# A change to a kernel

A Trainium2 kernel in Tile. Each change is traced through the code before it is run; then its result is given, and at the end why.

## The inputs

From the reference program:

~~~python
D_MODEL = 1024
BATCH = 1
SEQ = 256
DEPTH = 2
N_META = 16
HG_HEADS = 8
HG_DK = 128
HG_DV = D_MODEL // HG_HEADS
HG_DIM_K = HG_HEADS * HG_DK
HG_DIM_V = HG_HEADS * HG_DV
CHUNK = 16
PAD_FRONT = (-N_META) % CHUNK
CONV_DIM = D_MODEL
CONV_WIDTH = 31
D_FF = 2816
N_EXPERTS = 8
TOP_K = 2
D_FF_EXPERT = 3584
N_DENSE = (DEPTH + 1) // 2
N_MOE = DEPTH // 2
DN_ALPHA = (2 * DEPTH) ** 0.25
DN_BETA = (8 * DEPTH) ** -0.25
LN_EPS = 1e-5
RMS_EPS = 1e-6
OFF_Q = 0
OFF_F = OFF_Q + HG_DIM_K
OFF_I = OFF_F + HG_DIM_K
OFF_OG = OFF_I + HG_DIM_V
OFF_CV = OFF_OG + HG_DIM_V
OFF_CG = OFF_CV + CONV_DIM
OFF_GA = OFF_CG + CONV_DIM
OFF_GB = OFF_GA + D_MODEL
IN_COLS = OFF_GB + D_MODEL
kernel_name = "hgrn2_conformer_gated_moe_deepnorm"
~~~

The reference program's inputs, by name, type and shape:

~~~text
x: float32 [1, 256, 1024]
meta_tokens: float32 [16, 1024]
ln_in_g: float32 [1024]
ln_in_b: float32 [1024]
w_in: float32 [2, 1024, 8192]
lower_bounds: float32 [2, 1024]
hg_norm_g: float32 [2, 1024]
w_hg_out: float32 [2, 1024, 1024]
conv_w: float32 [2, 31, 1024]
conv_b: float32 [2, 1024]
conv_ln_g: float32 [2, 1024]
conv_ln_b: float32 [2, 1024]
w_conv_out: float32 [2, 1024, 1024]
w_out: float32 [2, 1024, 1024]
ln1_g: float32 [2, 1024]
ln1_b: float32 [2, 1024]
ffn_w_gate: float32 [1, 1024, 2816]
ffn_w_up: float32 [1, 1024, 2816]
ffn_w_down: float32 [1, 2816, 1024]
moe_router: float32 [1, 1024, 8]
moe_w_gate: float32 [1, 8, 1024, 3584]
moe_w_up: float32 [1, 8, 1024, 3584]
moe_w_down: float32 [1, 8, 3584, 1024]
ln2_g: float32 [2, 1024]
ln2_b: float32 [2, 1024]
~~~

## The kernel

This version passes the check below. Parts that the changes do not touch are left out, as marked.

~~~python
from contextlib import ExitStack
import concourse.bass as bass
import concourse.tile as tile
from concourse import mybir
from concourse.masks import make_identity
F32 = mybir.dt.float32
F32R = mybir.dt.float32r
I32 = mybir.dt.int32
U8 = mybir.dt.uint8
AF = mybir.ActivationFunctionType
ALU = mybir.AluOpType
AX = mybir.AxisListType
PSUM = bass.MemoryType.PSUM
P = 128
D = 1024
KB = D // P
NM = 16
S = 256
T = NM + S
NH = 8
TAPS = 31
PADL = TAPS - 1
FF = 2816
NE = 8
FFE = 3584
ALPHA = 4.0 ** 0.25
LN_EPS = 1e-5
RMS_EPS = 1e-6
G = FFE // 512
# ... lines 30 to 38 stand in the diff
PIECES = DENSE + 8 * 12 * G
MID = 3
# ... lines 41 to 49 stand in the diff
        "ln1_g", "ln1_b", "ln2_g", "ln2_b"]
def f32(ap):
    return ap.bitcast(F32)
class Halves:
    def __init__(self, tiles):
        self.t = tiles
    def blk(self, b, lo=0, hi=None):
        t = self.t[b // 4]
        return t[:, b % 4, lo:t.shape[2] if hi is None else hi]
class Priced:
    def __init__(self, eng, owner):
        self.eng, self.owner = eng, owner
# ... lines 62 to 80 left out
    def activation(self, out, in_, func, **k):
        self.need(func)
        return self.eng.activation(out, in_, func, **k)
class Trunk:
    def __init__(self, ctx, tc, I, out):
        self.ctx, self.tc, self.nc, self.I, self.out = ctx, tc, tc.nc, I, out
# ... lines 87 to 90 left out
        self.hs = pool("halves", 17)
# ... lines 92 to 102 left out
        self.A = Tables(self.nc.scalar)
    def name(self, s="t"):
        self.n += 1
        return f"{s}{self.n}"
    def half(self, n, dt=F32, nm="hs", k=4):
        return self.hs.tile([P, k, n], dt, tag="hs", name=self.name(nm))
    def wide(self, n):
        return self.hs.tile([P, 4, n], F32, tag="wide", name=self.name("wide"), bufs=2)
    def halves(self, n, dt=F32, nm="hs"):
        return Halves([self.half(n, dt, nm), self.half(n, dt, nm)])
    def tmp(self, shape, dt=F32):
        return self.tp.tile(shape, dt, tag="tmp", name=self.name("tmp"))
    def mm(self, shape=(P, 512)):
        return self.ps.tile(list(shape), F32, tag="mm", name=self.name("mm"))
    def ca(self, shape=(P, 512)):
        return self.pc.tile(list(shape), F32, tag="ca", name=self.name("ca"))
    def st(self, shape=(P, 512)):
        return self.pst.tile(list(shape), F32, tag="st", name=self.name("st"))
    def warm(self, n):
        ps = self.ca((P, P))
        for _ in range(n):
# ... lines 124 to 126 left out
    def pump(self):
        for _ in range(1 if self.fill else 2):
            if self.stream:
                try:
                    next(self.stream[0])
                except StopIteration:
                    self.stream.pop(0)
        self.t_dve = max(self.t_dve, self.t_pe - 6.0)
        while self.fill and self.t_dve < self.t_pe - 2.0:
            try:
                next(self.fill[0])
            except StopIteration:
                self.fill.pop(0)
    def drain(self):
        while self.stream:
            try:
                next(self.stream[0])
            except StopIteration:
                self.stream.pop(0)
    def finish_fill(self):
        while self.fill:
            try:
                next(self.fill[0])
            except StopIteration:
                self.fill.pop(0)
# ... lines 152 to 155 left out
    def split_half(self, hi, lo, src):
        self.A.activation(hi, src, AF.Copy, scale=0.5)
        self.V.scalar_tensor_tensor(lo, src, 0.5, f32(hi), op0=ALU.mult, op1=ALU.subtract)
    def split(self, hi, lo, src, eng=None):
        self.A.activation(hi, src, AF.Copy)
        (eng or self.V).tensor_tensor(lo, src, f32(hi), op=ALU.subtract)
    def plan(self):
        I = self.I
# ... lines 164 to 169 left out
        def both(*units):
            for a in range(0, D, 4 * P):
                for w, c0 in units:
                    piece(w, a, a + 4 * P, c0)
        def layer(l):
            wi = I["w_in"][l]
            mat = {n: (wi, i * D) for i, n in enumerate(["Q", "F", "I", "OG", "CV", "CG", "GA", "GB"])}
# ... lines 177 to 182 left out
            while order:
                if order[0] in (("CG", 0), ("CO", 0)):
                    both(at(*order.pop(0)), at(*order.pop(0)))
                else:
                    w, c = at(*order.pop(0))
                    rows(w, 0, D, c)
# ... lines 189 to 191 left out
        for j in range(1, FF // CW):
            rows(gate, 0, D, j * CW)
            rows(up, 0, D, j * CW)
# ... lines 195 to 198 left out
        self.units, self.plain = u, set()
        self.add_units(self.moe_seq([0], LANES), LANES)
# ... lines 201 to 203 left out
        self.held, self.done = {"raw": [], "whi": [], "wlo": [], "hs": [], "four": []}, 0
    def load_ahead(self, upto):
        while len(self.loaded) < min(upto, len(self.units)):
# ... lines 207 to 211 left out
            if where == "four":
                t = self.four(F32)
            else:
                pool = {"raw": self.rawp, "hs": self.hs}.get(where, self.wp)
                t = pool.tile([P, GR], F32, tag=where, name=self.name("raw"))
# ... lines 217 to 220 left out
    def place(self, i):
        live = {w: sum(j >= (self.done if j in self.plain else len(self.ready)) for j in x) for w, x in self.held.items()}
        if i in self.plain:
            for where, n in EXTRA.items():
                if i < END and live[where] < n and (where == "hs" or self.mp):
# ... lines 226 to 233 left out
    def splits(self, end):
        return sum(i not in self.plain for i in range(self.done, end)) if self.plain else 0
    def prep(self, upto):
        while len(self.ready) < min(upto, len(self.units)):
# ... lines 238 to 244 left out
            if i in self.plain:
                self.ready.append([t[:, :m].rearrange("p (k n) -> p k n", k=k)])
                continue
            if i >= self.used and self.splits(i) + max(sum(j >= self.done for j in self.held[x]) for x in ("whi", "wlo")) >= SPLIT:
# ... lines 249 to 274 left out
    def add_units(self, seq, plain=()):
        for item in seq:
            new = self.moe_units([item], plain)
            if item[1] in plain:
                self.plain.update(range(len(self.units), len(self.units) + len(new)))
            self.units += new
    def gemm(self, x, lo, n, evac, psums=None, start=True, stop=True, kmap=None, kouter=False, before=None):
# ... lines 282 to 285 left out
        ps = psums or [self.mm((P, n)) for _ in range(2)]
        its = [(i, c) for i in range(k) for c in range(2)] if kouter else [(i, c) for c in range(2) for i in range(k)]
        for j, (i, c) in enumerate(its):
# ... lines 289 to 292 left out
            first, last = start and i == 0, stop and i == k - 1
            nc.tensor.matmul(ps[c], w[i][0][:, a], xh, start=first, stop=False)
            nc.tensor.matmul(ps[c], w[i][0][:, a], xl, start=False, stop=False)
            nc.tensor.matmul(ps[c], w[i][1][:, a], xh, start=False, stop=last)
# ... lines 297 to 305 left out
    def gemm_both(self, x, n, evacs, other, before=None):
        nc = self.nc
        ps = [[f((P, n)) for _ in range(2)] for f in (self.mm, other)]
        for i in range(KB):
            if i % 4 == 0:
                w = [self.take(1) for _ in range(2)]
# ... lines 312 to 314 left out
            for part, y in ORD:
                for u in range(2):
                    for c in range(2):
                        first, last = i == 0 and (part, y) == ORD[0], i == KB - 1 and (part, y) == ORD[2]
                        nc.tensor.matmul(ps[u][c], w[u][i % 4][part][:, c * P:(c + 1) * P], (xh, xl)[y], start=first, stop=last)
# ... lines 320 to 328 left out
    def consts(self):
        nc, cp, I = self.nc, self.cp, self.I
# ... lines 331 to 333 left out
        nc.vector.memset(self.ones, 1.0 / D)
# ... lines 335 to 337 left out
    def level_bits(self):
        nc, cp = self.nc, self.cp
        a, b = [self.tmp([P, P], I32) for _ in range(2)]
        nc.gpsimd.iota(a, pattern=[[1, P]], base=0, channel_multiplier=0)
        nc.gpsimd.iota(b, pattern=[[0, P]], base=0, channel_multiplier=1)
        x = self.tmp([P, P])
# ... lines 344 to 348 left out
    def level_masks(self):
# ... lines 350 to 353 left out
        for h in (1, 2, 4, 8, 16):
            if h == 4:
                yield
            f = self.tmp([P, P])
# ... lines 358 to 360 left out
    def params(self):
        nc, cp, I = self.nc, self.cp, self.I
        first = self.tmp([2 * KB, P])
        for i, nm in enumerate(("ln_in_g", "ln_in_b")):
            nc.scalar.dma_start(first[i * KB:(i + 1) * KB], I[nm].rearrange("(b p) -> b p", p=P))
        raw = self.hs.tile([P, 5, P], F32, tag="hs", name="params")
# ... lines 367 to 386 left out
        def late():
# ... lines 388 to 390 left out
            for l, t in enumerate(taps):
# ... lines 392 to 394 left out
                self.A.activation(self.cw[l].rearrange("p j b -> p (j b)"), pt[:, :248], AF.Copy, scale=0.5)
# ... lines 396 to 400 left out
    def lower_bound(self):
# ... lines 402 to 404 left out
        t = self.tmp([P, 6, 8])
# ... lines 406 to 437 left out
    def load_tokens(self):
        nc, I = self.nc, self.I
        x, m = I["x"][0], I["meta_tokens"]
        self.xt = []
        for a, k in ((256, 16), (0, 128), (128, 128)):
            t = self.hs.tile([P, D], F32, tag="hs", name=self.name("xt"))
# ... lines 444 to 449 left out
    def input_norm(self, first):
        nc = self.nc
        (last, _, k), (t0, _, _), (t1, _, _) = self.xt
        mv = self.tok_mean(last, k)
# ... lines 454 to 459 left out
        self.A.activation(t0, t0, AF.Identity, scale=rs0, bias=nm)
        rs1 = self.rstd_col(mv1, P)
        nc.vector.tensor_scalar(last[:k], last[:k], mv[:k, 0:1], rs[:k], op0=ALU.subtract, op1=ALU.mult)
        nc.vector.tensor_scalar(t1, t1, mv1[:, 0:1], rs1, op0=ALU.subtract, op1=ALU.mult)
        self.prep(1)
        pt = self.st()
        nc.tensor.transpose(pt[:, :2 * KB], first, self.ident[:2 * KB, :2 * KB])
        gb = self.tmp([P, 2 * KB])
# ... lines 468 to 470 left out
        def block(b):
            if b == KB:
                late.pop()()
                return
            pt = self.ca((P, T))
            for t, a, k in self.xt:
                nc.tensor.transpose(pt[:, a:a + k], t[:k, b * P:(b + 1) * P], self.ident[:k, :k])
            f = self.tmp([P, T])
            g, c = gb[:, b:b + 1], gb[:, KB + b:KB + b + 1]
            nc.vector.tensor_scalar(f, pt, g, c, op0=ALU.mult, op1=ALU.add)
            self.A.activation(hi.blk(b), f, AF.Copy)
            if late:
                late.pop()()
            late.append(lambda: self.V.tensor_tensor(lo.blk(b), f, f32(hi.blk(b)), op=ALU.subtract))
        return (hi, lo), block
    def norm_sums(self, s, r, first, eng=None):
        nc = self.nc
        s1, s2 = s
        if first:
            self.A.activation(s1, r, AF.Copy)
            self.A.activation(s2, r, AF.Square)
        else:
            q = self.tmp(list(r.shape))
# ... lines 494 to 500 left out
    def rstd(self, mu, e2, n):
        v = self.tmp([P, n])
# ... lines 503 to 506 left out
        self.A.activation(v, v, AF.Ln, bias=self.eps[:, 0:1])
        self.A.activation(rs, v, AF.Exp, scale=-0.5)
# ... lines 509 to 515 left out
    def post_norm(self, r, s, g, b):
# ... lines 517 to 519 left out
        q = self.tmp([P, T])
# ... lines 521 to 527 left out
        v = self.tmp([P, T])
# ... lines 529 to 536 left out
        self.A.activation(v, v, AF.Ln, bias=self.eps[:, 0:1])
        self.A.activation(rs, v, AF.Exp, scale=-0.5)
# ... lines 539 to 541 left out
        for i in range(KB):
            t = self.tmp([P, T])
            c = self.col(b, i)
            self.V.scalar_tensor_tensor(t, r.blk(i), self.col(g, i), rs, op0=ALU.mult, op1=ALU.mult)
            if i % 2:
                self.A.activation(t, t, AF.Identity, bias=c)
                self.A.activation(hi.blk(i), t, AF.Copy)
# ... lines 549 to 555 left out
            if low and (i % 2 or i + ahead < KB):
                low.pop()()
        return hi, lo
    def residual(self, r, h, i):
        self.A.activation(r.blk(i), f32(h[0].blk(i)), AF.Copy, scale=ALPHA)
# ... lines 561 to 566 left out
    def conv(self, l, u, ready, s, t0, n, out):
        nc = self.nc
        cw = self.cw[l]
        for j in range(4):
# ... lines 571 to 573 left out
            acc = [self.st((P, n)) for _ in range(2)]
# ... lines 575 to 589 left out
        for _ in range(2):
# ... lines 591 to 597 left out
        ys = [u.blk(b, 0, n) for b in range(KB)]
        for y in ys:
            self.V.tensor_tensor(y, y, mu, op=ALU.subtract)
            yield
        for y in ys:
            self.V.tensor_tensor(y, y, rs, op=ALU.mult)
            yield
        for b, y in enumerate(ys):
            self.A.activation(y, y, AF.Silu, scale=self.col("conv_ln_g", b, l), bias=self.col("conv_ln_b", b, l))
            self.split(hi.blk(b), lo.blk(b), y, nc.gpsimd)
    def forget(self, l, j, f, k):
        def evac(i, ps):
            ff, kk = f[:, (2 * j + i) % 4, :], k[:, (2 * j + i) % 4, :]
            self.A.activation(ff, ps, AF.Sigmoid)
            self.A.activation(kk, ps, AF.Sigmoid, scale=-1.0)
            if l:
                lb, om = self.lb[:, 2 * j + i:2 * j + i + 1], self.omlb[:, 2 * j + i:2 * j + i + 1]
                self.A.activation(ff, ff, AF.Identity, scale=om, bias=lb)
                self.A.activation(kk, kk, AF.Copy, scale=om)
        return evac
    def values(self, i, ps, j):
        nc = self.nc
        a = (2 * j + i) % 4
        self.A.activation(self.vals[i], ps[:, :S], AF.Copy)
        self.A.activation(self.tail[:, a, :], ps[:, S:T], AF.Copy)
        def turn():
            pt = self.ca()
            for b in range(2):
                nc.tensor.transpose(pt[:, b * P:(b + 1) * P], self.vals[i][:, b * P:(b + 1) * P], self.ident)
            self.A.activation(self.v[:, :, 2 * j + i, :], pt[:, :S].rearrange("p (b v) -> p b v", b=2), AF.Copy)
            if a == 3:
                self.pend.append(turn_tail)
        def turn_tail():
            pt = self.ca((P, P))[:4 * NM]
            nc.tensor.transpose(pt, self.tail.rearrange("p a t -> p (a t)"), self.ident)
            self.A.activation(self.vt[:, j // 2, :], pt, AF.Copy)
        self.pend.append(turn)
    def attention(self, hf, f, k, q):
# ... lines 636 to 643 left out
        def products(h, r=1):
            b = banks[h, r] = []
            p = self.ca()
# ... lines 647 to 656 left out
            if h <= 8:
                d = self.ca((P, 2 * NM))[:4 * NM]
# ... lines 659 to 661 left out
        def keep(h, r=1):
            m, n = self.masks.get(h if r else 0), P - h if h >= 8 else P
            if h >= 32:
                for d, dst in zip(banks.pop((h, r)), (a0, a1)):
                    for s in range(0, P, 2 * h):
                        t = s // 2
                        self.A.activation(dst[s:s + h, :, s + h:s + 2 * h], d[s:s + h, :, t:t + h], AF.Copy)
                return
            for d, dst in zip(banks.pop((h, r)), (a0[:n, :, 0:P], a1[:n, :, 0:P], a2)):
# ... lines 671 to 676 left out
        def join(h):
# ... lines 678 to 683 left out
            last = lambda x: x[:, :, h - 1:h] if h <= 8 else x[:, :, :, h - 1:h]
            (fl, fr), (kl, _), (_, qr) = parts(f), parts(k), parts(q)
            fl, fr = last(fl), last(fr)
# ... lines 687 to 694 left out
        def products_128():
            p = banks[P] = self.ca((P, 4, P))
# ... lines 697 to 699 left out
        def products_256():
            p = banks[S] = self.ca((P, 2, 4, NM))
# ... lines 702 to 705 left out
        def keep_256():
            p = banks.pop(S)
            self.A.activation(a0[:, :, S:T], p[:, 0], AF.Copy)
            self.A.activation(a1[:, :, P:P + NM], p[:, 1], AF.Copy)
        hs = (1, 2, 4, 8, 16, 32, 64)
# ... lines 711 to 719 left out
        steps += [(lambda h=h: join(h // 2), lambda h=h: products(h), lambda h=h: keep(h)) for h in hs[2:]]
        steps += [(lambda: join(P // 2), products_128, lambda: self.A.activation(a0[:, :, P:S], banks.pop(P), AF.Copy)),
# ... lines 722 to 732 left out
    def heads(self, l, sog, o, t0, n):
# ... lines 734 to 736 left out
        for hd in range(NH + 1):
            if prev:
                ph, pp, sq = prev
                ms = self.ca((P, n))
                nc.tensor.matmul(ms, self.ones, sq, start=True, stop=True)
            cur = None
            if hd < NH:
                p = self.ca((P, T))
# ... lines 745 to 749 left out
            if prev:
                rs = self.tmp([P, n])
                self.A.activation(rs, ms, AF.Ln, bias=self.eps[:, 1:2], scale=float(D // P))
                self.A.activation(rs, rs, AF.Exp, scale=-0.5)
                f = self.tmp([P, n])
# ... lines 755 to 758 left out
            if cur:
                sq = self.tmp([P, n])
                self.A.activation(sq, cur[1][:, t0:T], AF.Square)
                prev = (*cur, sq)
            for _ in range(2 if cur else 1):
                yield
    def mixer(self, l, h, before=None, residual=None):
# ... lines 766 to 769 left out
        u = Halves([self.wide(T + PADL) for _ in range(2)])
# ... lines 771 to 776 left out
        sg = {}
        def gate(i, ps, j):
            sg[j, i] = self.tmp([P, T])
            self.A.activation(sg[j, i], ps, AF.Tanh, scale=0.5)
        def value(i, ps, j):
            V.scalar_tensor_tensor(u.blk(2 * j + i, PADL, T + PADL), sg.pop((j, i)), 1.0, ps, op0=ALU.add, op1=ALU.mult)
# ... lines 783 to 786 left out
        def pair(j):
            evacs = [lambda i, ps, f=f: f(i, ps, j) for f in (gate, value)]
            if j == 0:
                self.gemm_both(h, T, evacs, self.ca, before)
# ... lines 791 to 833 left out
        ge = to(ga, AF.Copy)
# ... lines 835 to 841 left out
        def merge(i, ps, j):
            b = 2 * j + i
            f = self.tmp([P, n])
# ... lines 845 to 853 left out
    def out_proj0(self, h, mx):
        r, s = Halves([self.wide(T) for _ in range(2)]), self.new_sums(T)
# ... lines 856 to 861 left out
    def ffn(self, h):
        nc, V = self.nc, self.V
        nb = FF // P
        gh = [self.half(T, F32R, "f_hi") for _ in range((nb + 3) // 4)]
        gl = [self.half(T, F32R, "f_lo") for _ in range((nb + 3) // 4)]
        hid = Halves(gh), Halves(gl)
        gs = {}
        def gate(i, ps, j):
            gs[j, i] = self.tmp([P, T])
            self.A.activation(gs[j, i], ps, AF.Silu)
        def up(i, ps, j):
            f = self.tmp([P, T])
            b = 2 * j + i
            V.tensor_tensor(f, gs.pop((j, i)), ps, op=ALU.mult)
            self.split(hid[0].blk(b), hid[1].blk(b), f)
        for j in range(FF // CW):
            evacs = [lambda i, ps, f=f, j=j: f(i, ps, j) for f in (gate, up)]
            if j == 0:
                self.gemm_both(h, T, evacs, self.ca)
# ... lines 881 to 884 left out
        r, s = Halves([self.wide(T) for _ in range(2)]), self.new_sums(T)
        for c in range(4):
# ... lines 887 to 889 left out
            for a, b in ((0, 8), (8, 16), (16, 22)):
                ps = self.gemm(hid, 0, T, (lambda i, ps, c=c: self.add_to(r, ps, 2 * c + i, s)) if b == 22 else None, psums=ps,
# ... lines 892 to 894 left out
    def bcast_rows(self, *names):
        nc = self.nc
        self.gb = {}
        for nm in names:
            t = self.four(F32)
            nc.gpsimd.dma_start(t, self.I[nm][1:2, :].to_broadcast([P, D]))
            self.gb[nm] = t
    def spread_rows(self, *names):
        nc = self.nc
        self.gb = {}
        rows = self.tmp([2 * len(names), D // 2])
        for i, nm in enumerate(names):
            self.gb[nm] = self.four(F32)
            nc.sync.dma_start(rows[2 * i:2 * i + 2], self.I[nm][1].rearrange("(c n) -> c n", c=2))
        def part(r, dst):
            ps = self.ca((P, 512))
            one = self.ident[:2 * len(names), r:r + 1].to_broadcast([2 * len(names), P])
            nc.tensor.matmul(ps, one, rows, start=True, stop=True)
            self.pend.append(lambda: self.A.activation(dst, ps, AF.Copy))
        self.tasks += [lambda r=2 * i + c, dst=self.gb[nm][:, c * 512:(c + 1) * 512]: part(r, dst)
                       for i, nm in enumerate(names) for c in range(2)]
    def router_weights(self):
        nc, cp = self.nc, self.cp
        self.rw = cp.tile([P, 2, KB, NE], F32, name="rw")
        g1 = [self.cols[:, self.colix[nm] + KB:self.colix[nm] + 2 * KB] for nm in ("ln1_g", "ln1_b")]
        for i in range(2):
            self.V.tensor_tensor(self.rw[:, i], self.rt, g1[i][:, :, None].to_broadcast([P, KB, NE]), op=ALU.mult)
        part = cp.tile([P, 2, NE], F32, name="rwp")
        for i in range(2):
            self.V.tensor_reduce(part[:, i], self.rw[:, i].rearrange("p k e -> p e k"), axis=AX.X, op=ALU.add)
        self.rsum = cp.tile([P, 2, NE], F32, name="rws")
        def total():
            ps = self.ca((P, 2, NE))
            nc.tensor.matmul(ps, self.ones, part, start=True, stop=True)
            self.A.activation(self.rsum, ps, AF.Copy, scale=float(D))
        return total
    def residual_tok(self, h, res):
        nc = self.nc
        res += [self.hs.tile([P, D], F32, tag="wide", name=self.name("res"), bufs=2) for _ in range(2)]
        for b in range(KB):
            f = self.tmp([P, S])
            nc.vector.tensor_tensor(f, f32(h[0].blk(b, NM, T)), f32(h[1].blk(b, NM, T)), op=ALU.add)
            yield
            pt = self.ca()
            for tt in range(2):
                nc.tensor.transpose(pt[:, tt * P:(tt + 1) * P], f[:, tt * P:(tt + 1) * P], self.ident)
            for tt in range(2):
                self.A.activation(res[tt][:, b * P:(b + 1) * P], pt[:, tt * P:(tt + 1) * P], AF.Copy, scale=ALPHA)
    def out_proj1(self, mx, res):
        nc = self.nc
        st = self.cp.tile([P, 2, 4, 6], F32, name="st1")
        lt = [self.st((P, NE)) for _ in range(2)]
        self.logit = self.cp.tile([P, 2, NE], F32, name="logit")
        def logits(j):
            pt = self.ca((P, 2, 2, P))
# ... lines 950 to 953 left out
            t = self.tmp([P, 2, S])
            self.A.activation(t, pt.rearrange("p i t n -> p i (t n)"), AF.Copy)
# ... lines 956 to 962 left out
        for j in range(4):
            w = self.take(2)
            ps = [self.mm((P, CW)) for _ in range(2)]
# ... lines 966 to 974 left out
            for tt in range(2):
# ... lines 976 to 985 left out
                elif late:
                    late.pop()()
# ... lines 988 to 994 left out
        self.A.activation(rs, rs, AF.Exp, scale=-0.5)
# ... lines 996 to 999 left out
        w, z = slice(0, CUT), slice(CUT, D)
# ... lines 1001 to 1007 left out
        centre(1, slice(0, D))
# ... lines 1009 to 1016 left out
        self.affine = [lambda: scale(1, slice(0, D)), lambda: (centre(0, z), scale(0, z))]
        return res
    def moe_consts(self):
        nc, cp, I = self.nc, self.cp, self.I
# ... lines 1021 to 1023 left out
        t = self.tmp([P, P])
# ... lines 1025 to 1029 left out
        self.tie = cp.tile([P, NE, NE], F32, name="tie")
        nc.gpsimd.memset(self.tie, 1.0)
        nc.gpsimd.affine_select(out=self.tie, in_=self.tie, compare_op=ALU.is_ge, fill=0.0, base=-1,
                                pattern=[[1, NE], [-1, NE]], channel_multiplier=0)
        self.rt = cp.tile([P, KB, NE], F32, name="rt")
        nc.gpsimd.dma_start(self.rt, I["moe_router"][0].rearrange("(k p) e -> p k e", p=P))
    def rank(self, out, x):
        v = self.nc.vector
        n = x.shape[1]
        sh = [P, n, NE, NE]
        gt, eq = self.tmp(sh), self.tmp(sh)
# ... lines 1041 to 1046 left out
    def route(self):
# ... lines 1048 to 1050 left out
        lg, rk, sel = self.logit, small("rk", [P, 2, NE]), small("sel", [P, 2, NE], F32R)
        self.rank(rk, lg)
        v.tensor_scalar(sel, rk, 1.5, None, op0=ALU.is_lt)
        nt, pp = self.st((P, 1, NE)), self.ca((P, 2, NE))
# ... lines 1055 to 1061 left out
        key, self.key = small("key", [P, 2, NE]), small("keyp", [P, 2, NE])
        v.scalar_tensor_tensor(key, pp, 1.0, f32(sel), op0=ALU.add, op1=ALU.mult)
        v.tensor_scalar(key, key, -1.0, None, op0=ALU.add)
        cnt = small("cnt", [P, 1, NE])
        at = small("at", [P, NE, NE])
        def sorted_by_count(out, x):
            n = x.shape[1]
            t = self.tmp([P, n, NE, NE])
            v.tensor_tensor(t, at[:, None].to_broadcast([P, n, NE, NE]), x[:, :, None, :].to_broadcast([P, n, NE, NE]),
                            op=ALU.mult)
            v.tensor_reduce(out, t, axis=AX.X, op=ALU.add)
        by, er = small("by", [P, 1, NE]), small("er", [P, 1, NE])
        ei, n = small("ei", [P, 2, NE]), small("ein", [P, 2, NE], I32)
# ... lines 1075 to 1080 left out
        def experts():
            v.tensor_tensor(at, er.to_broadcast([P, NE, NE]), self.iota[:, :NE, None].to_broadcast([P, NE, NE]), op=ALU.is_equal)
            sorted_by_count(ei[:, 0:1], self.iota[:, None, :NE])
            sorted_by_count(ei[:, 1:2], cnt)
            v.tensor_copy(n, ei)
        order = [ranks, experts, lambda: sorted_by_count(self.key, key), lambda: self.overflow(ei[:, 1])]
        exps, rest = self.gates(lg, f32(sel), sorted_by_count)
        self.exps, self.late = exps, [*order, rest]
        return key[:, :, FIRST:FIRST + 1]
    def overflow(self, count):
        v = self.nc.vector
        t = self.tmp([P, 5])
        self.over = self.cp.tile([P, 1], I32, name="over")
        for j, (p, cap) in enumerate(((0, SLIM), (1, FULL), (2, CAP), (4, SLIM), (5, THIN))):
# ... lines 1095 to 1098 left out
    def gates(self, lg, sel, sorted_by_count):
        nc, v = self.nc, self.nc.vector
        small = lambda nm, sh: self.cp.tile(sh, F32, name=nm)
        mx, ex, sm = small("mx", [P, 2]), small("ex", [P, 2, NE]), small("sm", [P, 2])
        self.gate = small("gatep", [P, 2, NE])
        def exps():
            v.tensor_reduce(mx, lg, axis=AX.X, op=ALU.max)
            v.tensor_tensor(ex, lg, mx[:, :, None].to_broadcast([P, 2, NE]), op=ALU.subtract)
            self.A.activation(ex, ex, AF.Exp)
            self.A.need(AF.Silu)
        def rest():
            v.tensor_tensor(ex, ex, sel, op=ALU.mult)
            v.tensor_reduce(sm, ex, axis=AX.X, op=ALU.add)
            v.reciprocal(sm, sm)
            v.tensor_tensor(ex, ex, sm[:, :, None].to_broadcast([P, 2, NE]), op=ALU.mult)
            sorted_by_count(self.gate, ex)
        return exps, rest
    def expert_of(self, p):
        if p == 0:
            return FIRST
        if p not in self.expert:
            self.expert[p] = self.nc.values_load(self.index[0:1, p:p + 1], engines=[mybir.EngineType.SP],
                                                 min_val=0, max_val=NE - 1)
# ... lines 1122 to 1128 stand in the diff
            e = self.expert_of(p)
            e = bass.ds(e, 1) if p else slice(e, e + 1)
            if kind == "d":
                r = c + h * P
                src = I["moe_w_down"][0, e, r:r + P, :]
            else:
                k = GR // n
                src = I["moe_w_gate" if kind == "g" else "moe_w_up"][0, e, k * h * P:k * (h + 1) * P, c:c + n]
            return src.rearrange("e (k p) n -> p (e k) n", p=P)
        units = []
        for kind, p, g in seq:
            c, n = self.groups(p, p in plain)[g]
# ... lines 1141 to 1147 stand in the diff
            items = []
            for g in range(n):
                items += [("g", p, g), ("u", p, g)]
                if g:
                    items.append(("d", p, g - 1))
            items.append(("d", p, n - 1))
            for i, item in enumerate(items):
                seq.append(item)
                for _ in range(int(SIDES[p][i]) if p in SIDES and plain else 0):
                    seq.append(extra.pop(0))
        return seq
    def one_hot(self, ps, key, width):
        n = len(ps)
        oh = self.mp.tile([P, 2, n, width], F32R, tag="oh", name=self.name("oh"), bufs=3)
        parts = [(0, FULL, 0), (FULL, width, CAP)] if width > CAP else [(0, width, 0)]
        for tt in range(2):
            for a, b, c in parts:
                sh = [P, n, b - a]
                self.nc.vector.tensor_tensor(oh[:, tt, :, a:b], self.iota[:, None, c:c + b - a].to_broadcast(sh),
                                             key[:, tt, ps[0]:ps[-1] + 1, None].to_broadcast(sh), op=ALU.is_equal)
        return oh
    def gather_slim(self, ps, key):
        nc = self.nc
        n = len(ps)
        per = min(KB, D // (n * SLIM))
        xs, box = {}, {"left": KB}
        def slice_(kk):
            def f():
                j = 2 * kk // per
                if j not in xs:
                    xs[j] = self.hs.tile([P, per, n, SLIM], F32, tag="hs", name=self.name("xg"))
                oh = box["oh"]
                pt = self.ca((P, 2, n, SLIM))
                for i in range(2):
                    k = 2 * kk + i
                    for part in range(2):
                        for tt in range(2):
                            nc.tensor.matmul(pt[:, i], self.parts[part][tt][:, k * P:(k + 1) * P], oh[:, tt],
                                             start=part == tt == 0, stop=part == tt == 1)
                def evac():
                    box["left"] -= 2
                    dst = xs[j][:, 2 * kk % per:2 * kk % per + 2]
                    if kk % 2:
                        self.A.activation(dst, pt, AF.Copy)
# ... lines 1192 to 1195 left out
        for i, p in enumerate(ps):
            self.x[p] = [lambda k, i=i, n=SLOTS[p]: xs[k // per][:, k % per, i, :n], box, i]
        self.tasks += [lambda: box.update(oh=self.one_hot(ps, key, SLIM))] + [slice_(kk) for kk in range(KB // 2)]
    def gather(self, ps, key, width, now=False):
        nc = self.nc
        n = len(ps) * width
        per = D // width
        xs, box = {}, {"left": KB}
        def tiles():
            box["oh"] = self.one_hot(ps, key, width)
            for p in ps:
                for part in range(2):
                    for j in range(KB // per):
                        xs[p, part, j] = self.hs.tile([P, per, width], F32R, tag="hs", name=self.name("xg"))
        def slice_(kk, part):
            def f():
                src, oh = self.parts[part], box["oh"]
                pt = self.ca((P, 2, len(ps), width))
                for i in range(2):
                    k = 2 * kk + i
                    for tt in range(2):
                        nc.tensor.matmul(pt[:, i], src[tt][:, k * P:(k + 1) * P], oh[:, tt], start=tt == 0, stop=tt == 1)
                def evac():
                    box["left"] -= 1
                    for i, p in enumerate(ps):
                        dst = xs[p, part, 2 * kk // per][:, 2 * kk % per:2 * kk % per + 2, :]
                        if part:
                            self.A.activation(dst, pt[:, :, i], AF.Copy)
                        else:
                            nc.vector.tensor_copy(dst, pt[:, :, i])
                self.pend.append(evac)
                if now:
                    self.flush()
            return f
        for i, p in enumerate(ps):
            self.x[p] = [[lambda k, part=part, p=p: xs[p, part, k // per][:, k % per, :] for part in range(2)], box, i]
        todo = [tiles] + [slice_(kk, part) for part in range(2) for kk in range(4)]
        if now:
            for f in todo:
                f()
        else:
            self.tasks += todo
    def gather_first(self, ht, key):
        nc = self.nc
        oh, x = self.one_hot([0], key, SLIM), self.hs.tile([P, KB, SLIM], F32, tag="hs", name=self.name("xg"))
        self.affine[1]()
        for kk in range(KB // 2):
            pt = self.ca((P, 2, SLIM))
            for i in range(2):
                k = 2 * kk + i
                for tt in (1, 0):
                    nc.tensor.matmul(pt[:, i], ht[tt][:, k * P:(k + 1) * P], f32(oh[:, tt, 0]), start=tt == 1, stop=tt == 0)
            dst = x[:, 2 * kk:2 * kk + 2]
            if kk % 2:
                self.A.activation(dst, pt, AF.Copy)
            else:
                nc.vector.tensor_copy(dst, pt)
        self.x[0] = [lambda k: x[:, k, :], {"left": 0, "oh": oh}, 0]
# ... lines 1254 to 1267 stand in the diff
                        for tt in range(2):
                            nc.tensor.matmul(pt[:, i], self.parts[part][tt][:, k * P:(k + 1) * P], oh[:, tt, 0],
                                             start=part == tt == 0, stop=part == tt == 1)
# ... lines 1271 to 1278 stand in the diff
            self.x[q] = [lambda k, q=q: xs[q][:, k, :], box, 0]
        self.tasks += [tiles] + [slice_(kk) for kk in range(4)]
    def moe_item(self, kind, p, g):
        nc = self.nc
        if kind == "d":
            if g == 0:
                self.y[p] = [[self.st((P, 512)) for _ in range(2)]]
            while (p, g) not in self.hid:
                self.flush()
                self.second()
            f, y = self.hid.pop((p, g)), self.y[p][0]
        else:
            x, bank = self.x[p][0], self.mm((P, 512))
        near = kind == "d" and p != NE - 1 and g == G - 2
        for h in range(4):
            w = self.take(1)
            if kind == "d":
                whi, wlo = w[0]
                for c in range(2):
# ... lines 1298 to 1300 left out
                    nc.tensor.matmul(y[c], f[0][:, h], wlo[:, cc], start=False, stop=h == 3 and g == G - 1)
# ... lines 1302 to 1307 left out
            if h in ((0, 2) if near else (1,)):
                self.flush()
            if near and h == 1:
                self.second()
            self.done = self.used
            self.prep(self.used + SPLIT - 1)
        if kind == "g":
            self.pend.append(lambda: self.silu(p, g, bank))
        elif kind == "u":
            self.pend.append(lambda: self.times(p, g, bank))
        elif g == G - 1:
            self.pend.append(lambda: self.finish(p))
    def plain_item(self, kind, p, g):
        nc = self.nc
        groups = self.groups(p, True)
        n = groups[g][1]
# ... lines 1324 to 1330 stand in the diff
            while any((q, g) not in self.hid for q, *_ in lanes):
# ... lines 1332 to 1339 stand in the diff
                    m = len(tile)
                    for c in range(2):
                        for i in range(h, h + most):
                            nc.tensor.matmul(y[c][tile[i % m], :], f(i), w[i - h][:, 0, c * 512:(c + 1) * 512],
                                             start=begin and i < m, stop=end and i >= n // P - m)
                if near or h == 0:
                    self.flush()
                if near and h == 0:
# ... lines 1348 to 1354 stand in the diff
            return
        banks = [self.mm((P, 512)) for _ in lanes]
        for h in range(n // P):
            w = self.take_plain()
            b = w.shape[1]
            for (q, _, tile), bank in zip(lanes, banks):
                m = n // len(tile)
                for i in range(b):
                    k = b * h + i
                    for j, t in enumerate(tile):
                        nc.tensor.matmul(bank[t, :m], self.x[q][0](k), w[:, i, j * m:(j + 1) * m], start=k == 0, stop=k == KB - 1)
            if h == n // P // 2 - 1:
                self.flush()
            self.done = self.used
            self.prep(self.used + SPLIT - 1)
        for (q, _, tile), d in zip(lanes, banks):
            f = self.silu if kind == "g" else self.times
# ... lines 1372 to 1379 stand in the diff
                    self.A.activation(w, y[c], AF.Copy)
# ... lines 1381 to 1387 stand in the diff
        self.A.activation(t, bank, AF.Silu)
        self.sg[p] = t
    def lane_tmp(self, p, plain):
# ... lines 1391 to 1397 stand in the diff
    def four(self, dt):
        return self.mp.tile([P, D], dt, tag="four", name=self.name("four"), bufs=6)
    def times(self, p, g, bank, plain=False):
        nc = self.nc
        m = bank.shape[1] // P
        f = self.lane_tmp(p, plain)[:, :m * P]
        nc.vector.tensor_tensor(f, self.sg.pop(p), bank, op=ALU.mult)
        def turn():
            pt = self.ca((P, m, P))
            for i in range(m):
                nc.tensor.transpose(pt[:, i, :], f[:, i * P:(i + 1) * P], self.ident)
            def split():
                fs = self.hs.tile([P, 2, 4, P], F32R, tag="hs", name=self.name("fs"))
                fh, fl = fs[:, 0], fs[:, 1]
# ... lines 1412 to 1418 stand in the diff
            self.pend.append(copy if plain else split)
        self.pend2.append(turn)
    def turned(self, p, oh, i, m, keep=False):
        x = f32(oh[:, :, i])
        box = []
        if oh.shape[3] == SLIM:
            n = SLOTS[p]
            t = self.tmp([P, 2, P // n, n])
            self.nc.vector.tensor_copy(t, x[:, :, None, :n].to_broadcast([P, 2, P // n, n]))
            x = t.rearrange("p t a s -> p t (a s)")
        def turn():
            box.append(self.four(F32R)[:, :m * 2 * P].rearrange("p (m t s) -> p m t s", m=m, t=2) if keep else
                       self.tmp([P, m, 2, P], F32R))
            pt = self.ca((P, m, 2, P))
            for j in range(m):
                for tt in range(2):
                    self.nc.tensor.transpose(pt[:, j, tt, :], x[:, tt, j * P:(j + 1) * P], self.ident)
            self.pend.append(lambda: self.A.activation(box[0], pt, AF.Copy))
        return box, turn
    def turn_ahead(self, p):
        _, box, i = self.x[p]
        self.ot[p], turn = self.turned(p, box["oh"], i, 1, True)
        self.tasks.append(turn)
    def finish(self, p):
        nc = self.nc
        ys = self.y.pop(p)
        _, box, i = self.x[p]
# ... lines 1446 to 1452 stand in the diff
                self.split(yh[:, w], yl[:, w], y[c])
            parts.append((yh, yl))
        m = len(ys)
        if p in self.ot:
            ot, todo = self.ot.pop(p), []
        else:
            ot, turn = self.turned(p, oh, i, m)
            todo = [turn]
        def back(tt, c):
            def f():
                w = slice(c * 512, (c + 1) * 512)
                z = self.ca((P, 512))
                k = 0
                for j in range(m):
                    for part in parts[j]:
                        nc.tensor.matmul(z, ot[0][:, j, tt, :], part[:, w], start=k == 0, stop=k == 2 * m - 1)
# ... lines 1469 to 1474 left out
        self.tasks = self.tasks + work if p == 1 else work + self.tasks
# ... lines 1476 to 1479 left out
    def moe_run(self, seq, start, ahead=0, plain=()):
        for n, (kind, p, g) in enumerate(seq):
            if kind == "g" and (p, g) in start:
                start[p, g]()
            while self.x[p][1]["left"]:
                if self.pend:
                    self.flush()
                else:
                    self.tasks.pop(0)()
            (self.plain_item if p in plain else self.moe_item)(kind, p, g)
            self.second()
            for i in range(4 if n < ahead else 1):
                if self.tasks:
                    if i:
                        self.flush()
                    self.tasks.pop(0)()
                    if n < ahead:
                        self.flush()
        while self.pend or self.pend2 or self.tasks:
            self.flush()
            self.second()
            if self.tasks:
                self.tasks.pop(0)()
    def moe(self, ht):
        nc = self.nc
        self.x, self.y, self.hid, self.sg, self.tasks, self.pend2, self.acc = {}, {}, {}, {}, [], [], ht
        self.prep(self.used + SPLIT)
        key = self.route()
        seq = self.moe_seq(ORDER, LANES)
        self.gather_first(ht, key)
        hh, hl = [[self.hs.tile([P, D], F32R, tag="hs", name=self.name("hp")) for _ in range(2)] for _ in range(2)]
        for tt in (1, 0):
            self.A.activation(hh[tt], ht[tt], AF.Copy)
            nc.vector.tensor_tensor(hl[tt], ht[tt], f32(hh[tt]), op=ALU.subtract)
# ... lines 1514 to 1533 stand in the diff
            for ps, cap in (((0,), SLIM), ((0,), FULL), ((1,), FULL), ((2, 3), CAP), ((4,), SLIM), ((5, 6, 7), THIN)):
                nc.vector.tensor_scalar(key2, self.key, -float(cap), None, op0=ALU.add)
                with ExitStack() as inner:
                    for p in ps:
                        self.y_hs = (p, cap) not in ((0, SLIM), (2, CAP))
                        n = nc.values_load(self.count[0:1, p:p + 1], min_val=0, max_val=S)
                        inner.enter_context(self.tc.If(n > cap))
                        seq = self.moe_seq([p])
                        self.add_units(seq)
                        self.gather([p], key2, CAP, now=True)
                        self.moe_run(seq, {})
            self.A.need(AF.Ln)
# ... lines 1546 to 1552 left out
    def last_norm(self, r):
# ... lines 1554 to 1559 left out
        self.A.activation(rs, rs, AF.Exp, scale=-0.5)
        w, z = slice(0, CUT), slice(CUT, D)
# ... lines 1562 to 1572 left out
    def setup(self):
        for _ in range(3):
# ... lines 1575 to 1580 left out
        for _ in range(4):
            yield
        total()
    def run(self):
# ... lines 1585 to 1618 left out
        self.mp = self.ctx.enter_context(self.tc.tile_pool(name="moe", bufs=2))
# ... lines 1620 to 1630 left out
def kernel(**inputs):
# ... lines 1632 to 1636 left out
    for name in _INS:
        a = np.ascontiguousarray(inputs[name])
        arrays[f"in_{name}_dram"] = a
        aps[name] = nc.dram_tensor(f"in_{name}_dram", a.shape, mybir.dt.from_np(a.dtype), kind="ExternalInput").ap()
    out = nc.dram_tensor("out_0_dram", (1, S, D), F32, kind="ExternalOutput").ap()
# ... lines 1642 to 1645 left out
~~~

## The check

Each version is built for the chip and then run in the instruction-level simulator with its race detector on. The run must end, and the outputs must be finite and agree with the reference within bounds. A version can fail by a data race, a semaphore race, a deadlock, NaN or inf, wrong values, a read of memory that it has not written, or a refusal by the build. The simulator fills memory that was never written with NaN and refuses most reads of bytes that still belong to an earlier tile. Tile gives a tile its slot at its first write; tiles of one tag take their slots in the order in which the code first writes them, while other ready work may be reordered; a deadlock over slots is found when the kernel is built. The race detector takes semaphore waits and drains, with what follows from them, as order. Queue order serves between TensorE's matmuls and transposes, except in the row-tile case below; on another engine it does not order a compute instruction's write after an earlier compute instruction's read, whatever the distance. It also counts as data races, when nothing orders them, two engines on one PSUM bank and 32-partition quadrant, reads included; two matmuls from different row tiles of one tiling mode into one bank and quadrant; and two Pool instructions in which different Q7 cores both read or both write the same 16 partitions, the cores being counted from each operand's start partition. A wait on an engine's compute instruction covers its earlier compute instructions. Most reads of SBUF or PSUM bytes last written under another tensor's name are refused, padding included.

## Change 1, to the kernel above

~~~diff
--- before.py
+++ after.py
@@ -30,9 +30,9 @@
 CW, CAP, SLIM, GR = 256, 128, 64, 1024
 FULL, SECOND = CAP + SLIM, "second"
 THIN = 32
-LANES = {0: ((0, SLIM),), 1: ((1, CAP), (SECOND, SLIM)), 4: ((4, SLIM),), 5: ((5, THIN),), 6: ((6, THIN),), 7: ((7, THIN),)}
+LANES = {0: ((0, SLIM),), 1: ((1, CAP), (SECOND, SLIM)), 3: ((3, CAP),), 4: ((4, SLIM),), 5: ((5, THIN),), 6: ((6, THIN),), 7: ((7, THIN),)}
 SLOTS = {q: n for lanes in LANES.values() for q, n in lanes}
-SIDE = 1
+SIDE = (3, 1)
 GROUPS = [(0, 1024), (1024, 1024), (2048, 1024), (3072, 512)]
 RAW, SPLIT, DENSE = 6, 6, 244
 END, EXTRA = DENSE + 30, {"hs": 8, "four": 4}
@@ -41,9 +41,9 @@
 BP = (2, 3, 3, 4)
 ORD = (0, 0), (0, 1), (1, 0)
 FIRST = NE - 1
-ORDER = [0, 2, 3, 4, 5, 6, 7]
-SIDES = {4: "001000100010", 5: "011010101011", 6: "011010101011", 7: "010101010000"}
-G23, GSL, GW = (0, 1), (2, 3), (3, 1)
+ORDER = [0, 2, 4, 5, 6, 7]
+SIDES = {4: "111101110111", 5: "112111121111", 6: "111111111110", 7: "111111100000"}
+G2, GSL, G3, GW = (0, 1), (2, 3), (2, 5), (5, 0)
 CUT = 768
 WARM = 22, 4, 11, 14, 13
 VECS = ["lower_bounds", "hg_norm_g", "conv_b", "conv_ln_g", "conv_ln_b",
@@ -1122,7 +1122,7 @@
         return self.expert[p]
     @staticmethod
     def groups(p, plain):
-        return GROUPS if plain and p != SIDE else [(c, 512) for c in range(0, FFE, 512)]
+        return GROUPS if plain and p not in SIDE else [(c, 512) for c in range(0, FFE, 512)]
     def moe_units(self, seq, plain=()):
         I = self.I
         def piece(kind, p, c, n, h):
@@ -1141,7 +1141,7 @@
             units += [lambda a=(kind, p, c, n, h): piece(*a) for h in range(n // P)]
         return units
     def moe_seq(self, positions, plain=()):
-        extra = [(kind, SIDE, g) for g in range(G) for kind in "gud"]
+        extra = [(kind, p, g) for p in SIDE for g in range(G) for kind in "gud"]
         seq = []
         for p in positions:
             n = len(self.groups(p, p in plain))
@@ -1254,14 +1254,15 @@
     def gather_lanes(self, p, key):
         nc = self.nc
         xs, box = {}, {"left": KB}
+        width = len(LANES[p]) * CAP
         def tiles():
-            box["oh"] = self.one_hot([p], key, 2 * CAP)
+            box["oh"] = self.one_hot([p], key, width)
             for q, n in LANES[p]:
                 xs[q] = self.hs.tile([P, KB, n], F32, tag="hs", name=self.name("xg"))
         def slice_(kk):
             def f():
                 oh = box["oh"]
-                pt = self.ca((P, 2, 2 * CAP))
+                pt = self.ca((P, 2, width))
                 for i in range(2):
                     k = 2 * kk + i
                     for part in range(2):
@@ -1271,8 +1272,12 @@
                 def evac():
                     box["left"] -= 2
                     b = slice(2 * kk, 2 * kk + 2)
-                    self.A.activation(xs[p][:, b], pt[:, :, :CAP], AF.Copy)
-                    nc.vector.tensor_copy(xs[SECOND][:, b], pt[:, :, CAP:FULL])
+                    if width == CAP and kk % 2:
+                        nc.vector.tensor_copy(xs[p][:, b], pt)
+                    else:
+                        self.A.activation(xs[p][:, b], pt[:, :, :CAP], AF.Copy)
+                    if width > CAP:
+                        nc.vector.tensor_copy(xs[SECOND][:, b], pt[:, :, CAP:FULL])
                 self.pend.append(evac)
             return f
         for q, n in LANES[p]:
@@ -1324,7 +1329,7 @@
         lanes = [(q, s, [slice(i, i + s) for i in range(0, P, s)]) for q, s in LANES[p]]
         most = max(len(tile) for *_, tile in lanes)
         if kind == "d":
-            if p == SIDE:
+            if p in SIDE:
                 self.y[p] = [[f((P, 512)) for _ in range(2)] for f, _ in zip((self.ca, self.mm), lanes)]
             elif g == 0:
                 self.y[p] = [[self.st((P, 512)) for _ in range(2)]]
@@ -1332,8 +1337,8 @@
                 self.flush()
                 self.second()
             last = len(groups) - 1
-            hid, begin, end = [self.hid.pop((q, g)) for q, *_ in lanes], p == SIDE or g == 0, p == SIDE or g == last
-            near = p != SIDE and p != NE - 1 and g == last - 1
+            hid, begin, end = [self.hid.pop((q, g)) for q, *_ in lanes], p in SIDE or g == 0, p in SIDE or g == last
+            near = p not in SIDE and p != NE - 1 and g == last - 1
             for h in range(0, n // P, most):
                 w = [self.take_plain() for _ in range(most)]
                 for (_, _, tile), f, y in zip(lanes, hid, self.y[p]):
@@ -1348,7 +1353,7 @@
                     self.second()
                 self.done = self.used
                 self.prep(self.used + SPLIT - 1)
-            if p == SIDE:
+            if p in SIDE:
                 self.pend.append(lambda: self.gain(p, g, self.y[p]))
             elif g == last:
                 self.pend.append(lambda: self.finish(p))
@@ -1372,8 +1377,8 @@
             self.pend.append(lambda f=f, a=(q, g, d[:, :n // len(tile)]): f(*a, True))
     def gain(self, p, g, ys):
         if g == 0:
-            self.sum = [self.four(F32) for _ in ys]
-        for s, y in zip(self.sum, ys):
+            self.sum[p] = [self.four(F32) for _ in ys]
+        for s, y in zip(self.sum[p], ys):
             for c in range(2):
                 w = s[:, c * 512:(c + 1) * 512]
                 if g == 0:
@@ -1381,7 +1386,7 @@
                 else:
                     self.nc.vector.tensor_tensor(w, w, y[c], op=ALU.add)
         if g == G - 1:
-            self.y[p] = [[s[:, c * 512:(c + 1) * 512] for c in range(2)] for s in self.sum]
+            self.y[p] = [[s[:, c * 512:(c + 1) * 512] for c in range(2)] for s in self.sum.pop(p)]
             self.finish(p)
     def silu(self, p, g, bank, plain=False):
         t = self.lane_tmp(p, plain)[:, :bank.shape[1]]
@@ -1391,7 +1396,7 @@
         if p == SECOND:
             t, self.shared = self.shared, None
             return t[:, 512:]
-        if p != 1 or not plain:
+        if p not in SIDE or not plain:
             return self.tmp([P, 512])
         self.shared = self.four(F32)
         return self.shared[:, :512]
@@ -1412,7 +1417,7 @@
                 self.split(fh, fl, pt)
                 self.hid[p, g] = fh, fl
             def copy():
-                fs = self.tmp([P, m, P]) if p in LANES and p != SIDE else self.hs.tile([P, m, P], F32, tag="hs", name=self.name("fs"))
+                fs = self.tmp([P, m, P]) if p in LANES and p not in SIDE + (SECOND,) else self.hs.tile([P, m, P], F32, tag="hs", name=self.name("fs"))
                 self.A.activation(fs, pt, AF.Copy)
                 n = SLOTS[p]
                 self.hid[p, g] = lambda h: fs[:, h % m, h // m * n:(h // m + 1) * n]
@@ -1446,7 +1451,7 @@
         oh = box["oh"]
         parts = []
         for y in ys:
-            yh, yl = [self.hs.tile([P, D], F32R, tag="hs", name=self.name("ys")) if self.y_hs or len(ys) == 2 else self.four(F32R)
+            yh, yl = [self.hs.tile([P, D], F32R, tag="hs", name=self.name("ys")) if self.y_hs or p in SIDE else self.four(F32R)
                       for _ in range(2)]
             for c in range(2):
                 w = slice(c * 512, (c + 1) * 512)
@@ -1514,20 +1519,21 @@
         self.exps()
         self.parts = hh, hl
         self.tasks += [lambda tt=tt: self.A.activation(ht[tt], ht[tt], AF.Copy, scale=ALPHA) for tt in range(2)]
-        self.ot, self.y_hs = {}, False
+        self.ot, self.sum, self.y_hs = {}, {}, False
         self.done = self.used
         self.add_units(seq[len(self.moe_seq([0], LANES)):], LANES)
         self.tasks += self.late
-        self.moe_run(seq, {G23: lambda: self.gather([2, 3], self.key, CAP),
+        self.moe_run(seq, {G2: lambda: self.gather([2], self.key, CAP),
                            GSL: lambda: self.gather_slim(range(4, NE), self.key),
-                           GW: lambda: self.gather_lanes(SIDE, self.key),
+                           G3: lambda: self.gather_lanes(3, self.key),
+                           GW: lambda: self.gather_lanes(1, self.key),
                            (7, 1): lambda: self.spread_rows("ln2_g", "ln2_b"),
                            (7, 2): lambda: self.turn_ahead(7)}, 2, LANES)
         self.A.need(AF.Ln)
         self.last_stats(ht)
     def moe_rest(self, ht):
         nc = self.nc
-        self.sum, self.sg, self.x, self.y = None, {}, {}, {}
+        self.sum, self.sg, self.x, self.y = {}, {}, {}, {}
         over = nc.values_load(self.over[0:1, 0:1], min_val=0, max_val=S)
         with self.tc.If(over > 0):
             key2 = self.cp.tile([P, 2, NE], F32, name="key2")
~~~

### Trace

1. The diff in order.
- Constants: `LANES` gains `3: ((3, CAP),)`, `SIDE` becomes `(3, 1)`, `ORDER` drops 3, `SIDES` is denser, and the start keys are G2 (0,1), GSL (2,3), G3 (2,5), GW (5,0).
- `groups`, `moe_seq`: position 3 uses 512-wide groups, and `extra` holds 3's items and then 1's.
- `gather_lanes`: width 128 or 256; tags "oh", "hs", "ca".
- `plain_item`: equality with SIDE becomes membership.
- `gain`: `self.sum` becomes a dict of "four" tiles.
- `lane_tmp`: position 3 takes its gate and product tiles from "four".
- `copy`: 3's `fs` comes from "hs".
- `finish`: `yh`/`yl` come from "hs" for SIDE.
- `moe`, `moe_rest`: `sum` initialised, starts rearranged.

2. Do the side items come out even? `extra` has 2·7·3 = 42 items. The strings sum to 10 (position 4), 14 (5), 11 (6) and 7 (7), which is 42. Each string has 12 characters, and four groups give 12 items. `pop(0)` never fails and nothing remains.

3. Are the gathers started in time? x[3] is set at (2,5), and 3's first item follows 4's first item. x[1] is set at (5,0). Extras number 21 and above are position 1's: 10 used in 4, then 11 more through index 8 of 5, so 1 begins after index 9 of 5. `while self.x[p][1]["left"]` completes any gather still pending.

4. Shapes for position 3. `one_hot([3], key, 128)` takes the branch `[(0, width, 0)]`, giving [P,2,1,128]. `pt` is [P,2,128], and `tensor_copy(xs[p][:, b], pt)` matches [P,2,128]. Each of the four evacuations subtracts 2 from 8. In `plain_item`, `tile` is one slice(0,128) and m = 512, so each matmul fills one 2 KiB bank, which is the limit. In `finish`, `oh.shape[3]` is 128, not SLIM, so `turned` transposes 128 columns with m = 1. These are legal. `gather([2])` has per = 8 and one tile per part, and the indices 2·kk % 8 fit.

5. Tag "oh", bufs=3. At (2,5) the live tiles are 2's, the slim one and 3's. At (5,0) they are slim, 3's and 1's, since 2's is last read by the turn in `finish(2)`. Three fit.

6. Tag "hs", 17 slots. Around position 5, counted high: `hh`/`hl` 4, slim 2, x3 1, x1 and SECOND 2, `fs` about 2, `finish(3)` 2. That is about 13. Early on, 8 prefetches + 4 + 1 + 2 is 15, less than with the old [2,3] gather. The "tmp" depth is left out.

7. Tag "four", bufs=6, is shared by the side sums, side gate and product tiles, `finish` for 2, 4, 5, 6 and 7, the two `gb` tiles and the kept `ot` of 7. During 3's run: one sum, gate, product, and two for a `finish`, so 5. At the changeover, `self.sum.pop(p)` and `finish(3)` read 3's sum before 1's first gain, so the dict does not add a long overlap.

8. The end needs the item order. Position 1's item 13 (u4) follows 6's d2. Then: 6 d3, 7 g0, 1 d4, 7 u0, 1 g5, 7 g1, 1 u5, 7 u1, 1 d5, 7 d0, 1 g6, 7 g2, 1 u6, 7 u2, 1 d6, 7 d1. The start (7,1) fires before 7 g1, and (7,2) before 7 g2.

9. Which task is popped where? `finish(6)` is queued after 6 d3 and runs in the flush inside 7 g0. Its work is the turn plus `back` for two tt and two c, five tasks; the list line itself is left out. The 23 items of position 6's stretch have emptied the older tasks. Pops: turn after 7 g0, then backs after 1 d4, 7 u0, 1 g5, 7 g1. The four `spread_rows` parts, added at 7 g1, go after 1 u5, 7 u1, 1 d5 and 7 d0. After 1 g6 the list is empty. At 7 g2 `turn_ahead(7)` appends its turn, and that turn is popped right after 7 g2. Even with six tasks in `finish(6)`, the spare pop at 1 g6 absorbs it.

10. Do the "four" tiles fit then? First writes in code order:
- `sum[1]`: two tiles, one per lane, held until `gain(1, 6)` and `finish(1)`.
- `gb`: two tiles, written by the part copies, held until the last norm.
- The gate tile of 1 g6: `silu` is pended after 1 g6 and runs in the flush inside 7 g2. That makes five.
- `ot` of 7: `box.append(self.four(F32R)...)` runs after 7 g2, and the copy runs in the flush inside 1 u6. That makes six, held until `finish(7)`'s `back`.
- The product tile of 1 u6: `times` is pended after 1 u6 and runs in the flush inside 7 u2. It is the seventh.

11. Can any of the six be released before the seventh's first write? The gate tile is last read by `tensor_tensor(f, self.sg.pop(p), bank, op=ALU.mult)` for lanes 1 and SECOND, and both write halves of that seventh tile. The sums need the gain from d6, whose `hid` comes from that product. `ot` is freed by `back` matmuls that need 7's `yh`/`yl`, which are "four" tiles later in tag order. `gb` is read by the last norm after all of this. None can go, and `ot` precedes the product tile in first-write order, so reordering cannot put it behind.

12. Could the count simply be misread, given that the old version passes with six slots? Old order: 6 d3, 1 u5, 7 g0, 7 u0, 1 d5, 7 g1, 7 u1, 1 g6, 7 d0, 7 g2, 1 u6, 7 u2. `finish(6)` runs inside 1 u5, and pops start there: turn, four backs through 7 g1, parts after 7 u1, 1 g6, 7 d0 and 7 g2. The `ot` turn is then popped only after 1 u6, so its copy is pended behind both `times`. The product takes slot six, the gate tile is freed, and `ot` reuses it. The same count gives exactly six. The new order drains one task earlier and puts `ot` in front.

13. Remaining places. `moe_rest` resets `self.sum` to a dict and its sequences are not plain, so `gain` is not reached. In `gather_lanes` with width 128, odd kk evacuates on VectorE and even kk on ScalarE, each from its own `ca` tile, and two live tiles never share a bank. Closed.

14. Weighing: the shapes, item counts, "oh" and "hs" hold. The "four" tag asks for a seventh tile while six are held, with every release behind it. That is a cycle over slots on every schedule, which the build would find. The residual doubt is the left-out work list of `finish`: two or more extra tasks there would move `ot` back behind the product. The forecast is a deadlock.

Verdict before the run: it deadlocks (chance of passing: 12 in 100).

### Result

The version deadlocked.

~~~text
DeadlockException: Deadlock detected!
Tile four2691_15554 (needed by I-15555, InstTensorTensor from kernel.py::1409) is waiting for a slot of tag 'four' of pool 'moe' (bufs=6); all of that tag's slots are held by four2349_13983, four2350_13984, four2601_15154, four2602_15156, four2672_15461, four2678_15490.
Tile raw2708_15614 (needed by I-15615, InstDMACopy from kernel.py::219) is waiting for a slot of tag 'raw' of pool 'raw' (bufs=6); all of that tag's slots are held by raw2671_15455, raw2673_15464, raw2682_15502, raw2684_15513, raw2695_15575, raw2696_15581.
If the tiles on a line above must be live at the same time, raise bufs= for their tag or give some of them another tag.
  line 1648, in kernel: with tile.TileContext(nc) as tc:
~~~

## Trying a fix

Steps 10 and 11 found it: `four2691_15554` at `tensor_tensor` is the product tile of 1 u6; the six holders match two sums, two `gb`, the gate tile and `ot`. The raw line likely follows from it. The product must be written before `ot`.

~~~diff
--- before.py
+++ after.py
@@ -43,5 +43,5 @@
 FIRST = NE - 1
 ORDER = [0, 2, 4, 5, 6, 7]
-SIDES = {4: "111101110111", 5: "112111121111", 6: "111111111110", 7: "111111100000"}
+SIDES = {4: "111101110111", 5: "112111121111", 6: "111111111110", 7: "111121000000"}
 G2, GSL, G3, GW = (0, 1), (2, 3), (2, 5), (5, 0)
 CUT = 768
~~~

Now 1 g6 and 1 u6 both follow 7 d0, so the flush inside 7 g2 writes the product as sixth tile, and the `ot` copy, flushed later, reuses the gate tile's slot. The string still sums to 7. Adjacent two-lane gate and up items ask more of "mm", whose depth is left out, but `silu` waits only for the finished gate. `finish(1)` still queues behind a popped `ot` turn. These risks look small. Chance of passing: 77 in 100.

The patched version passed the check.

The run passes: the move of 1 u6 ahead of 7 g2 removes the cycle over slots that the build found; the check ran it in the simulator, not on a chip. No bound is raised; only the order of the side items changes, and 1 d6 now comes ahead of 7 u2 as well. What it gives up is 7 g2 between 1 g6 and 1 u6. The forecast's "`silu` waits only for the finished gate" is too narrow: for position 1, `lane_tmp` takes the output from `self.four(F32)`, so it needs that slot too.

## Why change 1 failed

The rule that decides is the check's own text: a tile takes its slot at its first write, and tiles of one tag are first written in code order. A tile that is claimed ahead of time may therefore not take the last slot in front of a tile on which the release of every held slot waits.

Before the change the four `spread_rows` parts kept the task queue busy through 7 g2, and that delay alone put the product ahead of `ot`. No line of the kernel states that order.

On a chip. The build stops while the instructions are being ordered, so no program exists and nothing reaches a chip.

The trace in hindsight. Steps 8 to 11 decided it: the interleaving around 7 g2, the pop count, and six `four` tiles held when a seventh is asked for. The recount agrees: 10 + 14 + 11 + 7 = 42 side items, u4 after 6 d2, five tasks of `finish(6)` and four parts emptied by 7 d0. Step 12 also holds. Its "one task earlier" fits the pop of `ot` (after 7 g2 instead of after 1 u6); the queue itself empties two pops sooner relative to 7 g2.

Step 7's list of users of `four` is incomplete: `finish(0)` and the prefetches of `load_ahead` take such tiles too, though they are likely not among the holders at the end. Step 9, and with it the count behind the fix, rests on the left-out work list of `finish` and on the left-out `flush`; step 6 is an estimate. The message settles the doubt of step 14: extra tasks did not push `ot` back. The patched version leaves the pop of `ot` after 7 g2 and moves the product in front of it.

To carry over. When work is re-interleaved over a tag with fixed slots, list the long-lived tiles and the order of first writes at the tightest point, running the task queue by hand. A tile claimed ahead of time must not take the last slot if every release then waits for a tile that comes later in the tag's order.
